# A change to a kernel

A Trainium2 kernel in raw Bass. Each change is traced through the code before it is run; then its result is given, and at the end why.

## The inputs

From the reference program:

~~~python
D_MODEL = 1024
BATCH = 1
SEQ = 256
DEPTH = 2
GRID_W = 64
N_MEM = 256
HEAD_DIM = 64
N_MIXERS = 4
MIXER_WIDTH = D_MODEL // N_MIXERS
MIXER_HEADS = MIXER_WIDTH // HEAD_DIM
D_MIX = N_MIXERS * MIXER_WIDTH
NA_KH_MAX = 8
NA_KW = 16
NA_QCB = 16
NA_KCB = 32
RET_CHUNK = 128
ROPE_BASE = 10000.0
POOL_WINDOWS = (2, 4, 8, 16)
POOL_GROUP = MIXER_WIDTH // 4
GDN_CHUNK = 64
CONV_K = 4
MEM_HEADS = 4
MEM_HEAD_DIM = D_MODEL // MEM_HEADS
N_GROUPS = 4
EXPERTS_PER_GROUP = 8
N_EXPERTS = N_GROUPS * EXPERTS_PER_GROUP
TOP_K = 2
D_EXPERT = D_MODEL // 2
MOE_BLOCK = 128
EPS = 1e-6
F32 = jnp.float32
IN_SPLITS = (3 * MIXER_WIDTH, 7 * MIXER_WIDTH, 8 * MIXER_WIDTH, 12 * MIXER_WIDTH)
P_IN = 12 * MIXER_WIDTH + 4 * MIXER_HEADS
kernel_name = 'hybrid_parallel_heads_encoder'
_drawn_inputs = setup_inputs
def setup_inputs(seed: int = 0) -> dict:
    key = jax.random.key(seed)
    k = jax.random.split(key, 28)
    L, D, W, H = DEPTH, D_MODEL, MIXER_WIDTH, MIXER_HEADS
    def nrm(i, shape, scale):
        return jax.random.normal(k[i], shape, F32) * scale
    def gain(i, shape):
        return 1.0 + 0.05 * jax.random.normal(k[i], shape, F32)
    dt = jnp.exp(jax.random.uniform(k[10], (L, 2, H), F32, math.log(1e-3), math.log(1e-1)))
    return {
        'x': nrm(0, (BATCH, SEQ, D), 1.0),
        'mem': nrm(1, (BATCH, N_MEM, D), 1.0),
        'mix_norm_g': gain(2, (L, D)),
        'w_in': nrm(3, (L, D, P_IN), D ** -0.5),
        'na_rpb': nrm(4, (L, H, 2 * NA_KH_MAX - 1, 2 * NA_KW - 1), 0.1),
        'ret_norm_g': gain(5, (L, W)),
        'pool_w': nrm(6, (L, len(POOL_WINDOWS), POOL_GROUP, POOL_GROUP), POOL_GROUP ** -0.5),
        'pool_scale': gain(7, (L, W)),
        'gdn_conv_w': nrm(8, (L, CONV_K, 3 * W), CONV_K ** -0.5),
        'gdn_a_log': jnp.log(jax.random.uniform(k[9], (L, 2, H), F32, 1.0, 16.0)),
        'gdn_dt_bias': dt + jnp.log(-jnp.expm1(-dt)),
        'gdn_norm_g': gain(11, (L, HEAD_DIM)),
        'w_out': nrm(12, (L, D_MIX, D), D_MIX ** -0.5),
        'mem_q_norm_g': gain(13, (L, D)),
        'mem_kv_norm_g': gain(14, (L, D)),
        'mem_w_q': nrm(15, (L, D, D), D ** -0.5),
        'mem_w_k': nrm(16, (L, D, D), D ** -0.5),
        'mem_w_v': nrm(17, (L, D, D), D ** -0.5),
        'mem_w_o': nrm(18, (L, D, D), D ** -0.5),
        'ffn_norm_g': gain(19, (L, D)),
        'w_group': nrm(20, (L, D, N_GROUPS), D ** -0.5),
        'b_group': nrm(21, (L, N_GROUPS), 0.01),
        'w_router': nrm(22, (L, D, N_EXPERTS), D ** -0.5),
        'b_router': nrm(23, (L, N_EXPERTS), 0.01),
        'w_gate': nrm(24, (L, N_EXPERTS, D, D_EXPERT), D ** -0.5),
        'w_up': nrm(25, (L, N_EXPERTS, D, D_EXPERT), D ** -0.5),
        'w_down': nrm(26, (L, N_EXPERTS, D_EXPERT, D), D_EXPERT ** -0.5),
        'final_norm_g': gain(27, (D,)),
    }
def setup_inputs(seed=0):
    import zlib
    import numpy as np
    out = dict(_drawn_inputs(seed))
    spreads = {}
    factors = {'na_rpb': 3.076, 'mem_q_norm_g': 2.876, 'b_group': 8.0, 'b_router': 3.359}
    for name, (base, spread) in spreads.items():
        noise = np.random.default_rng([zlib.crc32(name.encode()), seed]).standard_normal(out[name].shape)
        drawn = base * np.exp(spread * noise) if base else spread * noise
        out[name] = jnp.asarray(drawn.astype(out[name].dtype))
    for name, factor in factors.items():
        out[name] = (out[name] * factor).astype(out[name].dtype)
    return out
~~~

## The kernel

This version passes the check below. Parts that the changes do not touch are left out, as marked.

~~~python
from contextlib import ExitStack
import numpy as np
import concourse.bass as bass
from concourse import mybir
F32 = mybir.dt.float32
I32 = mybir.dt.int32
U32 = mybir.dt.uint32
ALU = mybir.AluOpType
ACT = mybir.ActivationFunctionType
AX = mybir.AxisListType.X
P = 128
D = 1024
T = 256
TT = T // P
DC = D // P
DEPTH = 2
GRID_W = 64
ROWS = T // GRID_W
HD = 64
NH = 4
W = NH * HD
RPB_H, RPB_W = 15, 31
NE = 32
EPG = 8
NG = 4
DE = 512
CHUNK = 64
LEVELS = 6
QUAD = 4
SLOTS = 32
NQ = NE // QUAD
NSLOT = 4
ESLOT = 6
P_IN = 12 * W + 4 * NH
EPS = 1e-6
POOL_WINDOWS = (2, 4, 8, 16)
NEG = -1e30
PV_A, PQ_B, PK_B, PV_B, PG_B, PU_C, PG_D, PAB = 0, 256, 512, 768, 1024, 1280, 1536, 1792
PW = PAB + 4 * NH
CONSTS = {}
# ... lines 41 to 46 left out
NCONST = _at
def constant_tables():
    c = np.zeros((P, NCONST), np.float32)
    def put(name, value):
        at, width = CONSTS[name]
        c[:, at:at + width] = np.asarray(value, np.float32).reshape(P, width)
# ... lines 53 to 70 left out
    inv = np.float32(10000.0) ** (-np.arange(HD // 2, dtype=np.float32) / np.float32(HD // 2))
# ... lines 72 to 83 left out
    decay = np.stack([np.where(diff >= 0, np.exp(lg[h] * np.maximum(diff, 0)),
                               np.exp(lg[::-1][h] * np.maximum(-diff, 0))) for h in range(NH)]) * HD ** -0.5
# ... lines 86 to 93 left out
def encoder(nc, a, out, taps):
    ctx = ExitStack()
    with ctx:
        sb = lambda name, shape, dt=F32: ctx.enter_context(nc.sbuf_tensor(name, shape, dt))
        def wide(ap, n):
            return ap.rearrange("p (k o) -> p k o", o=1).to_broadcast([ap.shape[0], ap.shape[1], n])
        def again(ap, n):
            return ap.rearrange("p (o k) -> p o k", o=1).to_broadcast([ap.shape[0], n, ap.shape[1]])
# ... lines 102 to 104 left out
        xnT = sb("xnT", [P, DC, T])
        rpb = sb("rpb", [P, 2048])
        m1, m2, m3, m4 = (sb(f"m{k}", [P, 2048]) for k in (1, 2, 3, 4))
# ... lines 108 to 132 left out
        def c(name):
            at, width = CONSTS[name]
            return const[:, at:at + width]
        ident, anti, ones, blocks, before = c("ident"), c("anti"), c("ones"), c("blocks"), c("before")
# ... lines 137 to 145 left out
        bias = rpb[:, :].rearrange("p (t h k) -> p t h k", t=TT, h=NH)
        rot1 = m4[:, 0:1024].rearrange("p (t k) -> p t k", t=TT)
        rot2 = m4[:, 1024:2048].rearrange("p (t k) -> p t k", t=TT)
        bqkT = m3[:, 0:1024].rearrange("p (c t) -> p c t", c=4)
        retS = xn[:, :, :].rearrange("p t (u k) -> p (t u) k", k=512)
        ret_o = m4[:, 0:512]
        ret_s = m4[:, 512:1024]
        diffT = m3[0:HD, 1024:2048].rearrange("p (g t) -> p g t", g=4)
        units = lambda m: m.rearrange("p (u k) -> p u k", k=P)
        decay, lT, inv, invT = (units(m[:, :]) for m in (m1, m2, m3, m4))
        low = units(xn[:, :, :].rearrange("p t k -> p (t k)"))
        prod = units(rpb[:, :])
        qkv = conv_in[:, :, :].rearrange("p c t -> p (c t)")[:, 0:TT * 768].rearrange("p (t k) -> p t k", t=TT)
        qkT = xnT
        wT = m2[:, 0:1024].rearrange("p (d t f k) -> p d t f k", d=2, t=TT, f=2)
        qdT = m2[:, 1024:2048].rearrange("p (d t f k) -> p d t f k", d=2, t=TT, f=2)
        uval = m3[:, 0:1024].rearrange("p (u k) -> p u k", k=HD)
        decays = tables[:, 0:2048].rearrange("p (h k) -> p h k", h=NH)
        pools = tables[:, 2048:4096].rearrange("p (g s t) -> p g s t", g=4, s=TT)
        vbeta, kdec, kstate, qdec = (tables[:, 1024 * k:1024 * (k + 1)].rearrange("p (u k) -> p u k", k=HD) for k in range(4))
        xnf = xn[:, :, :].rearrange("p t k -> p (t k)")
        gdn_o = xnf[:, 1024:2048]
        state = small[:, 0:256].rearrange("p (d f e) -> p d f e", d=2, f=2)
        vnew = small[:, 256:512].rearrange("p (a f e) -> p a f e", a=2, f=2)
# ... lines 170 to 193 left out
        bank = [ctx.enter_context(nc.psum_tensor(f"bank{k}", [P, 512], F32)) for k in range(8)]
        sem = lambda name: ctx.enter_context(nc.semaphore(name))
# ... lines 196 to 201 left out
        mixer_sems = []
        def lsem(name):
            s = sem(name)
            mixer_sems.append(s)
            return s
        def esem(name):
            s = sem(name)
            layer_sems.append(s)
            return s
# ... lines 211 to 214 left out
        tables_in = lsem("tables_in")
        vec_full, vec_evac, act_full, act_evac = lsem("vec_full"), lsem("vec_evac"), lsem("act_full"), lsem("act_evac")
        vec_step, act_step, pool_step = lsem("vec_step"), lsem("act_step"), lsem("pool_step")
        squares, means, rstds, normed = lsem("squares"), lsem("means"), lsem("rstds"), lsem("normed")
        maxed, exped, probs_ready = lsem("maxed"), lsem("exped"), lsem("probs_ready")
        rotated, ret_silu, ret_var, ret_rstd, ret_done = lsem("rotated"), lsem("ret_silu"), lsem("ret_var"), lsem("ret_rstd"), lsem("ret_done")
        conved, conv_silu, qk_sums, qk_rstd, qk_ready = lsem("conved"), lsem("conv_silu"), lsem("qk_sums"), lsem("qk_rstd"), lsem("qk_ready")
        gate_in, gate_exp, gate_in2, gate_ln, g_ready = lsem("gate_in"), lsem("gate_exp"), lsem("gate_in2"), lsem("gate_ln"), lsem("g_ready")
        gdiff, gexp, dec_exp, dec_masked, low_ready = lsem("gdiff"), lsem("gexp"), lsem("dec_exp"), lsem("dec_masked"), lsem("low_ready")
        lT_ready, inv0_ready, scaled, vnew_ready = lsem("lT_ready"), lsem("inv0_ready"), lsem("scaled"), lsem("vnew_ready")
        state_ready, gdn_var, gdn_rstd, gdn_silu, gdn_done = lsem("state_ready"), lsem("gdn_var"), lsem("gdn_rstd"), lsem("gdn_silu"), lsem("gdn_done")
        r_max, r_exp, ind_ready, np_ready = lsem("r_max"), lsem("r_exp"), lsem("ind_ready"), lsem("np_ready")
        sel_built, sel_turned, selwT_ready, x_added = esem("sel_built"), esem("sel_turned"), esem("selwT_ready"), esem("x_added")
        gathered, xg_ready = [esem(f"gathered{k}") for k in range(2)], [esem(f"xg_ready{k}") for k in range(2)]
        gate_full, up_full, silu_ready, hid_ready = esem("gate_full"), esem("up_full"), esem("silu_ready"), esem("hid_ready")
        hid_turned, hidT_ready, y_full = esem("hid_turned"), esem("hidT_ready"), [esem(f"y_full{k}") for k in range(2)]
        y_ready, scattered = [esem(f"y_ready{k}") for k in range(2)], [esem(f"scattered{k}") for k in range(4)]
        units_free = esem("units_free")
        layer_done, quad_ready = esem("layer_done"), esem("quad_ready")
        ranks_moved = esem("ranks_moved")
        PRE_UNITS = 16
        slot = lambda n: n % NSLOT
        U_DQK, U_DVG, U_TOK, U_AQK, U_MK, U_MV, U_OUT, U_MQ, U_MO = 0, 1, 2, 5, 6, 8, 10, 12, 14
        last_reader = {}
        done = {}
        filled = {}
# ... lines 241 to 244 left out
        def _(pe):
            pe.wait_ge(const_in, 16)
            pe.wait_ge(preset, 2)
            with pe.Fori(0, DEPTH) as l:
# ... lines 249 to 251 left out
                def fill(r):
                    n = count[r]
                    if n >= 4:
                        pe.wait_ge(evac[r], n - 3)
                    return bank[(0 if r == "v" else 4) + n % 4]
                def end(r, mm, name=None, units=()):
                    mm.then_inc(full[r], 1)
                    count[r] += 1
                    if name:
                        done[name] = (evac[r], count[r])
                        filled[name] = (full[r], count[r])
                    for u in units:
                        last_reader[u] = (full[r], count[r])
                def need(name):
                    pe.wait_ge(*done[name])
                def unit(n):
                    if n < NSLOT:
                        pe.wait_ge(first_in[n], 16 * l + 16)
                    else:
                        pe.wait_ge(unit_in[slot(n)], 16 * (n // NSLOT))
                def turn_x(name, src, k):
                    pe.wait_ge(normed, 2 * (k + 1))
                    for t in range(TT):
                        for g in range(2):
                            b = fill("v")
                            for q in range(4):
                                mm = pe.transpose(b[:, q * P:(q + 1) * P], src[:, t, (4 * g + q) * P:(4 * g + q + 1) * P], ident)
                            end("v", mm, name)
                def feature_major(n, f, rhsT, r, name):
                    w = ring3(n, 512)
                    b = fill(r)
                    for q in range(2):
                        for ch in range(DC):
                            mm = pe.matmul(b[:, q * T:(q + 1) * T], w[:, ch, (f + q) * P:(f + q + 1) * P], rhsT[:, ch, :],
                                           start=ch == 0, stop=ch == DC - 1)
                    end(r, mm, name, (n,))
                def token_major(n, t, lhsT, r, name):
                    w = ring3(n, 512)
                    b = fill(r)
                    for ch in range(DC):
                        mm = pe.matmul(b[:, :], lhsT[:, ch, t * P:(t + 1) * P], w[:, ch, :], start=ch == 0, stop=ch == DC - 1)
                    end(r, mm, name, (n,))
                def memory_keys(n, f):
                    need("memT")
                    unit(U_MK + n)
                    feature_major(U_MK + n, f, memT, "a", "memK")
                def memory_values(n, t):
                    unit(U_MV + n)
                    token_major(U_MV + n, t, memT, "a", "memV")
                def turn_probs(k):
                    for h in range(NH):
                        pe.wait_ge(probs_ready, NH * k + h + 1)
                        b = fill("a")
                        for kc in range(2):
                            for t in range(TT):
                                mm = pe.transpose(b[:, (2 * kc + t) * P:(2 * kc + t + 1) * P], prob[:, h, t, kc * P:(kc + 1) * P], ident)
                        end("a", mm, f"probT{k}{h}")
# ... lines 309 to 455 left out
                    for t in range(TT):
                        mm = pe.transpose(b[:, f * T + t * P:f * T + (t + 1) * P], ret_o[:, t * W + f * P:t * W + (f + 1) * P], ident)
                end("v", mm, "yB")
                memory_keys(1, 0)
                for q in range(4):
                    pe.wait_ge(inv0_ready, q + 1)
                    b = fill("a")
                    for k in range(4):
                        mm = pe.transpose(b[:, k * P:(k + 1) * P], invT[:, 4 * q + k, :], ident)
                    end("a", mm, f"inv{q}")
                    done[f"inv0{q}"] = done[f"inv{q}"]
                for n in range(1, LEVELS):
                    pe.wait_ge(low_ready, 2 * n)
                    for q in range(4):
                        need(f"inv{q}")
                        b = fill("a")
                        for k in range(4):
                            u = 4 * q + k
                            mm = pe.matmul(b[:, k * P:(k + 1) * P], low[:, u, :], inv[:, u, :], start=True, stop=True)
                        end("a", mm, f"prod{q}")
                        if q == 3:
                            filled[f"low_used{n}"] = filled["prod3"]
                    for q in range(4):
                        need(f"prod{q}")
                        if n > 1:
                            need(f"invT{q}")
                        if n < LEVELS - 1:
                            b = fill("v")
                            for k in range(4):
                                u = 4 * q + k
                                mm = pe.matmul(b[:, k * P:(k + 1) * P], invT[:, u, :], prod[:, u, :], start=True, stop=True)
                            end("v", mm, f"inv{q}")
                        b = fill("v")
                        for k in range(4):
                            u = 4 * q + k
                            mm = pe.matmul(b[:, k * P:(k + 1) * P], prod[:, u, :], invT[:, u, :], start=True, stop=True)
                        end("v", mm, f"invT{q}")
                pe.wait_ge(scaled, 4)
                for d in range(2):
                    b = fill("a")
                    for t in range(TT):
                        for f in range(2):
                            u0 = (2 * d + t) * NH + 2 * f
                            mm = pe.transpose(b[:, (2 * t + f) * P:(2 * t + f + 1) * P],
                                              qdec[:, u0:u0 + 2, :].rearrange("p u k -> p (u k)"), ident)
                    end("a", mm, "qdT")
                need("invT3")
                for d in range(2):
                    b = fill("a")
                    for k in range(8):
                        u = 8 * d + k
                        mm = pe.matmul(b[:, k * HD:(k + 1) * HD], invT[:, u, :], vbeta[:, u, :], start=True, stop=True)
                    end("a", mm, "uval")
                for d in range(2):
                    b = fill("a")
                    for par in range(2):
# ... lines 512 to 518 left out
                for s in range(4):
                    where = [(d, (s if d == 0 else 3 - s) // 2, (s if d == 0 else 3 - s) % 2) for d in range(2)]
                    if s:
# ... lines 522 to 530 left out
                        for par in range(2):
# ... lines 532 to 537 left out
                            end("a", mm, f"gdn_q{s}")
                    pe.wait_ge(vnew_ready, 4 * (s + 1))
                    if s < 3:
                        for d, t, hf in where:
# ... lines 542 to 624 left out
                    def unit(n):
                        pe.wait_ge(expert_in[n % ESLOT], 16 * (n // ESLOT + 1) + 16 * (12 // ESLOT) * use)
                        return ring[:, n % ESLOT, :].rearrange("p (e k) -> p e k", e=QUAD)
# ... lines 628 to 679 left out
        def _(v):
# ... lines 681 to 686 left out
            with v.Fori(0, DEPTH) as l:
                n_own = [0]
                n_in = [0]
                def own(ins):
                    n_own[0] += 1
                    ins.then_inc(vec_step, 1)
                    v.wait_ge(vec_step, n_own[0])
                def take():
                    v.wait_ge(vec_full, n_in[0] + 1)
                    return bank[n_in[0] % 4]
                def taken(ins):
                    n_in[0] += 1
                    ins.then_inc(vec_evac, 1)
                    v.wait_ge(vec_evac, n_in[0])
                def norm(src, dst, k):
                    v.wait_ge(squares, 2 * (k + 1))
                    v.tensor_scalar(ss[:, k, 2:4], ss[:, k, 0:2], 1.0 / D, EPS, ALU.mult, ALU.add).then_inc(means, 1)
                    v.wait_ge(rstds, k + 1)
                    for t in range(TT):
                        v.tensor_scalar(dst[:, t, :], src[:, t, :], rstd[:, k, t:t + 1], None, ALU.mult).then_inc(normed, 1)
                def take_turned(dstT, k):
                    for t in range(TT):
                        for g in range(2):
                            b = take()
                            taken(v.tensor_tensor(dstT[:, 4 * g:4 * g + 4, t * P:(t + 1) * P], b[:, :].rearrange("p (c k) -> p c k", c=4),
                                                  wide(gains[:, k, 4 * g:4 * g + 4], P), ALU.mult))
                mx = dsm[:, 240:248].rearrange("p (h t) -> p h t", t=TT)
                def scores(mask):
                    for h in range(NH):
                        b = take()
                        bv = b[:, :].rearrange("p (t k) -> p t k", t=TT)
                        if mask:
                            taken(v.tensor_tensor(prob[:, h], bv, again(c("band"), TT), ALU.add))
                        else:
                            taken(v.tensor_copy(prob[:, h], bv))
                        own(v.tensor_reduce(mx[:, h, :], prob[:, h], AX, ALU.max))
                        v.tensor_scalar(mx[:, h, :], mx[:, h, :], -1.0, None, ALU.mult).then_inc(maxed, 1)
                def weights(k):
                    for h in range(NH):
                        v.wait_ge(exped, 2 * (NH * k + h + 1))
                        own(v.reciprocal(stat[:, 2 * h:2 * h + 2], stat2[:, 2 * h:2 * h + 2]))
                        v.tensor_tensor(prob[:, h], prob[:, h], wide(stat[:, 2 * h:2 * h + 2], T), ALU.mult).then_inc(probs_ready, 1)
# ... lines 729 to 739 left out
                for k in range(4):
                    for ch in range(6):
# ... lines 742 to 746 left out
                        if k < 3:
                            n_own[0] += 1
                            ins.then_inc(vec_step, 1)
                        else:
                            ins.then_inc(conved, 1)
                        if k < 3 and ch == 5:
                            v.wait_ge(vec_step, n_own[0])
                for t in range(TT):
                    v.wait_ge(*done[f"gate{t}"])
                ab = projv[:, :, PAB:PAB + 16]
                t16 = lambda k: dcol(k).rearrange("p (t u) -> p t u", t=TT)
# ... lines 758 to 774 left out
                for n in range(2):
                    v.wait_ge(*done[f"tok{n}0"])
                for t in range(TT):
                    src = projv[:, t, PQ_B:PQ_B + 512].rearrange("p (h k) -> p h k", k=HD)
# ... lines 779 to 806 left out
                weights(0)
                v.wait_ge(*filled["probT03"])
                gc4 = unit_col(GC)
                for d in range(2):
# ... lines 811 to 822 left out
                taken(v.tensor_copy(ret_o, b[:, :]))
                o3 = ret_o.rearrange("p (u k) -> p u k", k=HD)
                s3 = ret_s.rearrange("p (u k) -> p u k", k=HD)
                own(v.tensor_reduce(stat[:, 0:8], o3, AX, ALU.add))
                own(v.tensor_scalar(stat[:, 0:8], stat[:, 0:8], 1.0 / HD, None, ALU.mult))
                own(v.tensor_tensor(o3, o3, wide(stat[:, 0:8], HD), ALU.subtract))
                own(v.tensor_tensor(s3, o3, o3, ALU.mult))
                own(v.tensor_reduce(stat[:, 0:8], s3, AX, ALU.add))
                v.tensor_scalar(stat[:, 8:16], stat[:, 0:8], 1.0 / HD, EPS, ALU.mult, ALU.add).then_inc(ret_var, 1)
                v.wait_ge(dec_masked, 4)
                v.wait_ge(*filled["probT03"])
                for par in range(2):
                    b = take()
                    for d in range(2):
                        u0 = (2 * d + par) * 4
                        ins = v.tensor_tensor(lT[:, u0:u0 + 4, :], b[:, :].rearrange("p (u k) -> p u k", u=4), decay[:, u0:u0 + 4, :], ALU.mult)
                    taken(ins)
                for par in range(2):
                    b = take()
# ... lines 842 to 857 left out
                for q in range(4):
                    d = q // 2
                    o = invT[:, 4 * q:4 * q + 4, :]
                    own(v.tensor_tensor(o, lT[:, 4 * q:4 * q + 4, :], again(level[:, 0, d, :], 4), ALU.mult))
                    v.tensor_tensor(o, again(ident, 4), o, ALU.subtract).then_inc(inv0_ready, 1)
                b4, e4, s4 = unit_col(BETA), unit_col(EGC), unit_col(ESL)
                be4 = unit_col(T0)
                def scale_rows(dst, w, col):
                    for d in range(2):
                        for par in range(2):
                            for t in range(TT):
                                u0 = ((2 * d + par) * TT + t) * 2
                                v4 = qkv[:, t, :].rearrange("p (w f a k) -> p w a f k", w=3, f=2, a=2)
                                ins = v.tensor_tensor(dst[:, u0:u0 + 2, :], v4[:, w, par], wide(col[:, t, d, par::2], HD), ALU.mult)
                    ins.then_inc(scaled, 1)
                for n in range(1, LEVELS):
                    for q in range(4):
                        for m in ((inv, invT) if n < LEVELS - 1 else (invT,)):
                            if n == 1 and m is inv:
                                v.wait_ge(*done[f"inv0{q}"])
                            b = take()
                            o = m[:, 4 * q:4 * q + 4, :]
                            taken(v.tensor_tensor(o, o, b[:, :].rearrange("p (u k) -> p u k", u=4), ALU.subtract))
                    if n == 1:
                        v.wait_ge(gexp, 3)
                        v.wait_ge(*filled["diffT"])
                        own(v.tensor_tensor(dcol(T0), dcol(BETA), dcol(EGC), ALU.mult))
                        scale_rows(vbeta, 2, b4)
                    if n == 2:
                        scale_rows(kdec, 1, be4)
                    if n == 3:
                        scale_rows(kstate, 1, s4)
                        for d in range(2):
                            for t in range(TT):
                                ins = v.tensor_tensor(qdec[:, (2 * d + t) * NH:(2 * d + t + 1) * NH, :], qkv[:, t, 0:W].rearrange("p (h k) -> p h k", h=NH),
                                                      wide(e4[:, t, d, :], HD), ALU.mult)
                        ins.then_inc(scaled, 1)
                v.wait_ge(*done["uval"])
                ov = gdn_o.rearrange("p (d t f a e) -> p d t a f e", d=2, t=TT, f=2, a=2)
                u6 = uval.rearrange("p (d a t f) e -> p d a t f e", d=2, a=2, t=TT)
                for s in range(4):
                    where = [(d, (s if d == 0 else 3 - s) // 2, (s if d == 0 else 3 - s) % 2) for d in range(2)]
                    for par in range(2):
                        if s:
                            b = take()
                        for d, t, hf in where:
                            r = slice(hf * HD, (hf + 1) * HD)
                            if s:
                                v.tensor_tensor(vnew[r, par], u6[r, d, par, t], b[r, 0:P].rearrange("p (f e) -> p f e", f=2), ALU.subtract).then_inc(vnew_ready, 1)
                            else:
                                v.tensor_copy(vnew[r, par], u6[r, d, par, t]).then_inc(vnew_ready, 1)
                        if s:
                            taken(v.tensor_copy(stat2[:, 0:1], b[:, 0:1]))
# ... lines 911 to 922 left out
                    if s:
                        v.wait_ge(*done[f"gdn_q{s}"])
                    b = take()
                    for d, t, hf in where:
# ... lines 927 to 946 left out
                def add_to_x():
                    for n in range(2):
                        for t in range(TT):
                            b = take()
                            o = x[:, t, n * 512:(n + 1) * 512]
                            taken(v.tensor_tensor(o, o, b[:, :], ALU.add))
# ... lines 953 to 1054 left out
        def _(s):
            s.wait_ge(x_in, 16)
            with s.Fori(0, DEPTH) as l:
                n_in = [0]
                def take():
                    s.wait_ge(act_full, n_in[0] + 1)
                    return bank[4 + n_in[0] % 4]
                def taken(ins):
                    n_in[0] += 1
                    ins.then_inc(act_evac, 1)
                def squares_of(src, junk, k):
                    for t in range(TT):
                        s.activation(junk[:, t, :], src[:, t, :], ACT.Square, accum_out=ss[:, k, t:t + 1]).then_inc(squares, 1)
                def exps(k):
                    for h in range(NH):
                        s.wait_ge(maxed, NH * k + h + 1)
                        for t in range(TT):
                            s.activation(prob[:, h, t, :], prob[:, h, t, :], ACT.Exp, bias=dsm[:, 240 + 2 * h + t:241 + 2 * h + t],
                                         accum_out=stat2[:, 2 * h + t:2 * h + t + 1]).then_inc(exped, 1)
                def memory_keys(n, f):
                    b = take()
                    taken(s.copy(memK[:, 4 * n + f:4 * n + f + 2, :], b[:, :].rearrange("p (c t) -> p c t", c=2)))
                def memory_values(n, t):
                    b = take()
                    taken(s.copy(memV[:, t, n * 512:(n + 1) * 512], b[:, :]))
# ... lines 1080 to 1087 left out
                for ch in range(6):
                    s.wait_ge(conved, ch + 1)
                    s.activation(convT[:, ch, :], convT[:, ch, :], ACT.Silu).then_inc(conv_silu, 1)
                s.wait_ge(*done["gate1"])
                s.activation(projv[:, :, PG_D:PG_D + W], projv[:, :, PG_D:PG_D + W], ACT.Silu).then_inc(gdn_silu, 1)
                s.wait_ge(gate_in, 1)
# ... lines 1094 to 1099 left out
                for n in range(1, 3):
                    b = take()
                    taken(s.copy(projv[:, 0, n * 512:(n + 1) * 512], b[:, :]))
                s.wait_ge(*done["tok21"])
                s.wait_ge(*done["tok20"])
                s.activation(projv[:, :, PG_B:PG_B + W], projv[:, :, PG_B:PG_B + W], ACT.Silu).then_inc(ret_silu, 1)
                b = take()
# ... lines 1107 to 1116 left out
                s.activation(dcol(ESL), dcol(T0), ACT.Exp).then_inc(gexp, 1)
                s.wait_ge(*done["gc"])
                s.activation(egl, egl, ACT.Exp).then_inc(gexp, 1)
                for h in range(NH):
# ... lines 1121 to 1127 left out
                for q in range(4):
                    s.wait_ge(vec_evac, done["gc"][1] + q + 1)
                    o = decay[:, 4 * q:4 * q + 4, :]
                    s.activation(o, o, ACT.Exp).then_inc(dec_exp, 1)
                memory_keys(0, 2)
                for f in range(2):
                    b = take()
                    taken(s.copy(diffT[:, 2 * f:2 * f + 2, :], b[0:HD, :].rearrange("p (c t) -> p c t", c=2)))
                memory_keys(1, 0)
                for q in range(4):
                    b = take()
                    taken(s.copy(inv[:, 4 * q:4 * q + 4, :], b[:, :].rearrange("p (u k) -> p u k", u=4)))
                for n in range(1, LEVELS):
                    for q in range(4):
                        b = take()
                        taken(s.copy(prod[:, 4 * q:4 * q + 4, :], b[:, :].rearrange("p (u k) -> p u k", u=4)))
                for d in range(2):
                    b = take()
                    taken(s.copy(qdT[:, d].rearrange("p t f k -> p (t f) k"), b[:, :].rearrange("p (u k) -> p u k", u=4)))
                for d in range(2):
                    b = take()
                    taken(s.copy(uval[:, 8 * d:8 * d + 8, :], b[:, :].rearrange("p (u k) -> p u k", u=8)))
                for d in range(2):
                    b = take()
                    taken(s.copy(wT[:, d].rearrange("p t f k -> p (t f) k"), b[:, :].rearrange("p (u k) -> p u k", u=4)))
# ... lines 1153 to 1164 left out
                memory_values(1, 1)
                s.wait_ge(*done["x_mix1"])
                squares_of(x, xn, 2)
                for n in range(2):
# ... lines 1169 to 1175 left out
                for h in range(NH):
                    b = take()
                    taken(s.copy(attT[:, 2 * h:2 * h + 2, :], b[:, :].rearrange("p (c t) -> p c t", c=2)))
                s.wait_ge(*done["x_mem1"])
                squares_of(x, xn, 3)
                s.wait_ge(r_max, 1)
# ... lines 1182 to 1185 left out
                def expert_pass(it):
                    s.wait_ge(sel_turned, it)
                    s.copy(selwT, bank[2][:, 0:T].rearrange("p (t k) -> p t k", t=TT)).then_inc(selwT_ready, 1)
                    s.wait_ge(gate_full, it)
                    s.activation(silu_g, bank[3][:, :], ACT.Silu).then_inc(silu_ready, 1)
                    s.wait_ge(hid_turned, it)
                    s.copy(hidT, bank[5][:, :].rearrange("p (c s) -> p c s", c=4)).then_inc(hidT_ready, 1)
                    for n in range(2):
                        s.wait_ge(y_full[n], it)
                        s.copy(y_e[:, n * 512:(n + 1) * 512], bank[6 + n][:, :]).then_inc(y_ready[n], 1)
                with s.Fori(0, rounds) as k:
                    with s.Fori(0, NQ) as q:
# ... lines 1198 to 1204 left out
        def _(g):
            g.wait_ge(preset, 2)
            g.wait_ge(const_in, 16)
            with g.Fori(0, DEPTH) as l:
                def root(k):
                    g.wait_ge(means, k + 1)
                    g.tensor_tensor(rstd[:, k, :], ss[:, k, 2:4], mhalf[:, 0:2], ALU.pow).then_inc(rstds, 1)
# ... lines 1212 to 1214 left out
                g.tensor_tensor(stat, stat2, mhalf[:], ALU.pow).then_inc(qk_rstd, 1)
                for q in range(4):
                    g.wait_ge(dec_exp, q + 1)
                    o = decay[:, 4 * q:4 * q + 4, :]
                    g.tensor_tensor(o, o, again(tri[:, q // 2, :], 4), ALU.mult).then_inc(dec_masked, 1)
                g.wait_ge(ret_var, 1)
                g.tensor_tensor(stat[:, 0:8], stat[:, 8:16], mhalf[:, 0:8], ALU.pow).then_inc(ret_rstd, 1)
                g.wait_ge(inv0_ready, 4)
                for n in range(1, LEVELS):
                    if n > 1:
                        g.wait_ge(*filled[f"low_used{n - 1}"])
                    for d in range(2):
                        g.tensor_tensor(low[:, 8 * d:8 * d + 8, :], lT[:, 8 * d:8 * d + 8, :], again(level[:, n, d, :], 8), ALU.mult).then_inc(low_ready, 1)
                g.wait_ge(gdn_var, 1)
                g.tensor_tensor(stat[:, 0:8], stat[:, 8:16], mhalf[:, 0:8], ALU.pow).then_inc(gdn_rstd, 1)
                root(2)
                root(3)
                g.drain().then_inc(layer_done, 1)
                g.wait_ge(layer_go, l + 1)
                g.sem_inc(layer_seen, 1)
            g.wait_ge(last_mean, 1)
            g.tensor_tensor(rstd[:, 0, :], ss[:, 0, 2:4], mhalf[:, 0:2], ALU.pow).then_inc(last_rstd, 1)
        @block.sync
        def _(sp):
            def unit_source(layer, n):
                names = {U_DQK: ("w_in", 2048), U_DVG: ("w_in", 2560), U_TOK: ("w_in", 512), U_TOK + 1: ("w_in", 1024),
                         U_TOK + 2: ("w_in", 1536), U_AQK: ("w_in", 0)}
                for u, name in ((U_MK, "mem_w_k"), (U_MV, "mem_w_v"), (U_OUT, "w_out"), (U_MQ, "mem_w_q"), (U_MO, "mem_w_o")):
                    names[u], names[u + 1] = (name, 0), (name, 512)
                name, lo = names[n]
                w = a[name][layer:layer + 1] if isinstance(layer, int) else a[name][bass.ds(layer, 1)]
                return w[:, :, lo:lo + 512].rearrange("l (c p) n -> p (l c) n", p=P)
            def unit_tile(n):
                return ring[:, slot(n), :].rearrange("p (c k) -> p c k", c=DC)
            sp.dma_start(x[:], a["x"].rearrange("b (t p) d -> p (b t) d", p=P)).then_inc(x_in, 16)
            sp.dma_start(const[:], a["consts"]).then_inc(const_in, 16)
            for k, name in enumerate(("mix_norm_g", "mem_q_norm_g", "mem_kv_norm_g", "ffn_norm_g", "ffn_norm_g")):
                order = "l (c p) -> p l c" if k < 4 else "l (p c) -> p l c"
                sp.dma_start(all_gains[:, k, :, :], a[name].rearrange(order, p=P), allow_slow_non_contiguous=True).then_inc(gains_in, 16)
            for n in range(NSLOT):
                sp.dma_start(unit_tile(n), unit_source(0, n)).then_inc(first_in[n], 16)
            with sp.Fori(0, DEPTH) as l:
                lay = lambda name: a[name][bass.ds(l, 1)]
                n_par = [0]
                def param(dst, src):
                    sp.dma_start(dst, src, allow_slow_non_contiguous=True).then_inc(params_in, 16)
                    n_par[0] += 1
                sp.dma_start(mem_tok, a["mem"].rearrange("b (t p) d -> p (b t) d", p=P)).then_inc(mem_in, 16)
# ... lines 1263 to 1285 left out
                def expert_unit(n, first):
                    name, k = (("w_gate", n), ("w_up", n - 4), ("w_down", n - 8))[n // 4]
                    rows_of = a[name].rearrange("l e (p c) f -> (l e) p (c f)", p=P)[bass.ds(first, QUAD)]
                    sp.dma_start(ring[:, n % ESLOT, :].rearrange("p (e k) -> p e k", e=QUAD),
                                 rows_of[:, :, 1024 * k:1024 * (k + 1)].rearrange("e p k -> p e k")).then_inc(expert_in[n % ESLOT], 16)
                RELEASE = (1, 2, 3, 4, 4, 5, 6, 7, 7, 8, 9, 10)
                def units(q, lo, hi, released):
                    first = sp.snap(l * NE + QUAD * q)
                    for n in range(lo, hi):
                        sp.wait_ge(units_free, released + RELEASE[(n + 12 - ESLOT) % 12])
                        if n == lo or n % 4 == 0:
                            sp.sem_inc(pass_seen, 1)
                        expert_unit(n, first)
                for n in range(NSLOT, PRE_UNITS):
                    if n == U_MO:
                        sp.wait_ge(*filled["yD"])
                        expert_unit(4, l * NE)
                    sp.wait_ge(*last_reader[n - NSLOT])
                    sp.dma_start(unit_tile(n), unit_source(l, n)).then_inc(unit_in[slot(n)], 16)
                for n in (0, 1, 5, 2, 3):
                    if n == 5:
                        sp.wait_ge(*filled["mem_scores"])
                    else:
                        sp.wait_ge(*last_reader[PRE_UNITS - NSLOT + n])
# ... lines 1310 to 1337 left out
N_PARAMS = 16
_INS = ("x", "mem", "mix_norm_g", "w_in", "na_rpb", "ret_norm_g", "pool_w", "pool_scale", "gdn_conv_w", "gdn_a_log", "gdn_dt_bias",
        "gdn_norm_g", "w_out", "mem_q_norm_g", "mem_kv_norm_g", "mem_w_q", "mem_w_k", "mem_w_v", "mem_w_o", "ffn_norm_g", "w_group",
        "b_group", "w_router", "b_router", "w_gate", "w_up", "w_down", "final_norm_g")
def kernel(**inputs):
    import concourse.bacc as _bacc
    from concourse.bass_utils import run_bass_kernel_spmd as _run
    nc = _bacc.Bacc("TRN2", target_bir_lowering=False, num_devices=1)
    small_tables, big_tables = constant_tables()
    arrays = {name: np.ascontiguousarray(inputs[name]) for name in _INS}
    arrays["consts"], arrays["big_consts"] = small_tables, big_tables
    a = {name: nc.dram_tensor(f"in_{name}", v.shape, F32, kind="ExternalInput").ap() for name, v in arrays.items()}
    out = nc.dram_tensor("out_0", (1, T, D), F32, kind="ExternalOutput").ap()
    encoder(nc, a, out, {})
    r = _run(nc, [{f"in_{name}": v for name, v in arrays.items()}], core_ids=[0])
    return r.results[0]["out_0"]
~~~

## The check

Each version is built for the chip and then run in the instruction-level simulator with its race detector on. The run must end, and the outputs must be finite and agree with the reference within bounds. A version can fail by a data race, a semaphore race, a deadlock, NaN or inf, wrong values, a read of memory that it has not written, or a refusal by the build. The simulator fills memory that was never written with NaN and refuses most reads of bytes that still belong to an earlier tile.

## Change 1, to the kernel above

~~~diff
--- before.py
+++ after.py
@@ -152,11 +152,15 @@
         ret_s = m4[:, 512:1024]
         diffT = m3[0:HD, 1024:2048].rearrange("p (g t) -> p g t", g=4)
         units = lambda m: m.rearrange("p (u k) -> p u k", k=P)
-        decay, lT, inv, invT = (units(m[:, :]) for m in (m1, m2, m3, m4))
+        decay, lT, invT = (units(m[:, :]) for m in (m1, m2, m4))
         low = units(xn[:, :, :].rearrange("p t k -> p (t k)"))
         prod = units(rpb[:, :])
         qkv = conv_in[:, :, :].rearrange("p c t -> p (c t)")[:, 0:TT * 768].rearrange("p (t k) -> p t k", t=TT)
         qkT = xnT
+        dense = lambda m: m.rearrange("p (u k) -> p u k", k=CHUNK)
+        inv_d, invT_d = dense(m3[:, 0:1024]), dense(m3[:, 1024:2048])
+        prod_d = dense(xnT[:, 0:4, :].rearrange("p c t -> p (c t)"))
+        half = [slice(hf * CHUNK, (hf + 1) * CHUNK) for hf in range(2)]
         wT = m2[:, 0:1024].rearrange("p (d t f k) -> p d t f k", d=2, t=TT, f=2)
         qdT = m2[:, 1024:2048].rearrange("p (d t f k) -> p d t f k", d=2, t=TT, f=2)
         uval = m3[:, 0:1024].rearrange("p (u k) -> p u k", k=HD)
@@ -221,7 +225,7 @@
         conved, conv_silu, qk_sums, qk_rstd, qk_ready = lsem("conved"), lsem("conv_silu"), lsem("qk_sums"), lsem("qk_rstd"), lsem("qk_ready")
         gate_in, gate_exp, gate_in2, gate_ln, g_ready = lsem("gate_in"), lsem("gate_exp"), lsem("gate_in2"), lsem("gate_ln"), lsem("g_ready")
         gdiff, gexp, dec_exp, dec_masked, low_ready = lsem("gdiff"), lsem("gexp"), lsem("dec_exp"), lsem("dec_masked"), lsem("low_ready")
-        lT_ready, inv0_ready, scaled, vnew_ready = lsem("lT_ready"), lsem("inv0_ready"), lsem("scaled"), lsem("vnew_ready")
+        prod_zeros, invT_ready, prod_dense, inv0_ready, scaled, vnew_ready = lsem("prod_zeros"), lsem("invT_ready"), lsem("prod_dense"),  lsem("inv0_ready"), lsem("scaled"), lsem("vnew_ready")
         state_ready, gdn_var, gdn_rstd, gdn_silu, gdn_done = lsem("state_ready"), lsem("gdn_var"), lsem("gdn_rstd"), lsem("gdn_silu"), lsem("gdn_done")
         r_max, r_exp, ind_ready, np_ready = lsem("r_max"), lsem("r_exp"), lsem("ind_ready"), lsem("np_ready")
         sel_built, sel_turned, selwT_ready, x_added = esem("sel_built"), esem("sel_turned"), esem("selwT_ready"), esem("x_added")
@@ -462,34 +466,30 @@
                     b = fill("a")
                     for k in range(4):
                         mm = pe.transpose(b[:, k * P:(k + 1) * P], invT[:, 4 * q + k, :], ident)
-                    end("a", mm, f"inv{q}")
-                    done[f"inv0{q}"] = done[f"inv{q}"]
+                    end("a", mm, f"inv{q // 2}")
+                done["inv00"], done["inv01"] = done["inv0"], done["inv1"]
+                pe.wait_ge(prod_zeros, 2)
+                def product(out, d, left, right):
+                    for k in range(8):
+                        mm = pe.matmul(out[:, k * CHUNK:(k + 1) * CHUNK], left[:, 8 * d + k, :], right[:, 8 * d + k, :], start=True, stop=True)
+                    return mm
                 for n in range(1, LEVELS):
-                    pe.wait_ge(low_ready, 2 * n)
-                    for q in range(4):
-                        need(f"inv{q}")
+                    for d in range(2):
+                        pe.wait_ge(low_ready, 2 * (n - 1) + d + 1)
+                        need(f"inv{d}")
                         b = fill("a")
-                        for k in range(4):
-                            u = 4 * q + k
-                            mm = pe.matmul(b[:, k * P:(k + 1) * P], low[:, u, :], inv[:, u, :], start=True, stop=True)
-                        end("a", mm, f"prod{q}")
-                        if q == 3:
-                            filled[f"low_used{n}"] = filled["prod3"]
-                    for q in range(4):
-                        need(f"prod{q}")
-                        if n > 1:
-                            need(f"invT{q}")
+                        end("a", product(b, d, low, inv_d), f"prod{d}")
+                        filled[f"low_used{n}{d}"] = filled[f"prod{d}"]
+                    for d in range(2):
                         if n < LEVELS - 1:
+                            pe.wait_ge(prod_dense, 2 * (n - 1) + d + 1)
+                            pe.wait_ge(invT_ready, 2 * (n - 1) + d + 1)
                             b = fill("v")
-                            for k in range(4):
-                                u = 4 * q + k
-                                mm = pe.matmul(b[:, k * P:(k + 1) * P], invT[:, u, :], prod[:, u, :], start=True, stop=True)
-                            end("v", mm, f"inv{q}")
+                            end("v", product(b, d, invT, prod_d), f"inv{d}")
+                        need(f"prod{d}")
+                        pe.wait_ge(invT_ready, 2 * (n - 1) + d + 1)
                         b = fill("v")
-                        for k in range(4):
-                            u = 4 * q + k
-                            mm = pe.matmul(b[:, k * P:(k + 1) * P], prod[:, u, :], invT[:, u, :], start=True, stop=True)
-                        end("v", mm, f"invT{q}")
+                        end("v", product(b, d, prod, invT_d))
                 pe.wait_ge(scaled, 4)
                 for d in range(2):
                     b = fill("a")
@@ -499,7 +499,7 @@
                             mm = pe.transpose(b[:, (2 * t + f) * P:(2 * t + f + 1) * P],
                                               qdec[:, u0:u0 + 2, :].rearrange("p u k -> p (u k)"), ident)
                     end("a", mm, "qdT")
-                need("invT3")
+                pe.wait_ge(invT_ready, 2 * LEVELS)
                 for d in range(2):
                     b = fill("a")
                     for k in range(8):
@@ -829,6 +829,8 @@
                 own(v.tensor_tensor(s3, o3, o3, ALU.mult))
                 own(v.tensor_reduce(stat[:, 0:8], s3, AX, ALU.add))
                 v.tensor_scalar(stat[:, 8:16], stat[:, 0:8], 1.0 / HD, EPS, ALU.mult, ALU.add).then_inc(ret_var, 1)
+                for h, other in (half, half[::-1]):
+                    v.memset(prod[h, :, other], 0.0).then_inc(prod_zeros, 1)
                 v.wait_ge(dec_masked, 4)
                 v.wait_ge(*filled["probT03"])
                 for par in range(2):
@@ -870,14 +872,27 @@
                                 v4 = qkv[:, t, :].rearrange("p (w f a k) -> p w a f k", w=3, f=2, a=2)
                                 ins = v.tensor_tensor(dst[:, u0:u0 + 2, :], v4[:, w, par], wide(col[:, t, d, par::2], HD), ALU.mult)
                     ins.then_inc(scaled, 1)
+                v.wait_ge(inv0_ready, 4)
+                for d in range(2):
+                    for h in half:
+                        ins = v.tensor_copy(invT_d[h, 8 * d:8 * d + 8, :], invT[h, 8 * d:8 * d + 8, h])
+                    ins.then_inc(invT_ready, 1)
                 for n in range(1, LEVELS):
-                    for q in range(4):
-                        for m in ((inv, invT) if n < LEVELS - 1 else (invT,)):
-                            if n == 1 and m is inv:
-                                v.wait_ge(*done[f"inv0{q}"])
+                    for d in range(2):
+                        u8 = slice(8 * d, 8 * d + 8)
+                        if n < LEVELS - 1:
+                            if n == 1:
+                                v.wait_ge(*done[f"inv0{d}"])
                             b = take()
-                            o = m[:, 4 * q:4 * q + 4, :]
-                            taken(v.tensor_tensor(o, o, b[:, :].rearrange("p (u k) -> p u k", u=4), ALU.subtract))
+                            taken(v.tensor_tensor(inv_d[:, u8, :], inv_d[:, u8, :], b[:, :].rearrange("p (u k) -> p u k", u=8), ALU.subtract))
+                        b = take()
+                        bv = b[:, :].rearrange("p (u k) -> p u k", u=8)
+                        for h in half:
+                            ins = v.tensor_tensor(invT[h, u8, h], invT_d[h, u8, :], bv[h], ALU.subtract)
+                        if n < LEVELS - 1:
+                            ins = v.tensor_tensor(invT_d[:, u8, :], invT_d[:, u8, :], bv, ALU.subtract)
+                        taken(ins)
+                        v.sem_inc(invT_ready, 1)
                     if n == 1:
                         v.wait_ge(gexp, 3)
                         v.wait_ge(*filled["diffT"])
@@ -1136,11 +1151,18 @@
                 memory_keys(1, 0)
                 for q in range(4):
                     b = take()
-                    taken(s.copy(inv[:, 4 * q:4 * q + 4, :], b[:, :].rearrange("p (u k) -> p u k", u=4)))
+                    for h in half:
+                        ins = s.copy(inv_d[h, 4 * q:4 * q + 4, :], b[h, :].rearrange("p (u k) -> p u k", u=4)[:, :, h])
+                    taken(ins)
                 for n in range(1, LEVELS):
-                    for q in range(4):
+                    for d in range(2):
                         b = take()
-                        taken(s.copy(prod[:, 4 * q:4 * q + 4, :], b[:, :].rearrange("p (u k) -> p u k", u=4)))
+                        bv = b[:, :].rearrange("p (u k) -> p u k", u=8)
+                        if n < LEVELS - 1:
+                            s.copy(prod_d[:, 8 * d:8 * d + 8, :], bv).then_inc(prod_dense, 1)
+                        for h in half:
+                            ins = s.copy(prod[h, 8 * d:8 * d + 8, h], bv[h])
+                        taken(ins)
                 for d in range(2):
                     b = take()
                     taken(s.copy(qdT[:, d].rearrange("p t f k -> p (t f) k"), b[:, :].rearrange("p (u k) -> p u k", u=4)))
@@ -1221,9 +1243,9 @@
                 g.tensor_tensor(stat[:, 0:8], stat[:, 8:16], mhalf[:, 0:8], ALU.pow).then_inc(ret_rstd, 1)
                 g.wait_ge(inv0_ready, 4)
                 for n in range(1, LEVELS):
-                    if n > 1:
-                        g.wait_ge(*filled[f"low_used{n - 1}"])
                     for d in range(2):
+                        if n > 1:
+                            g.wait_ge(*filled[f"low_used{n - 1}{d}"])
                         g.tensor_tensor(low[:, 8 * d:8 * d + 8, :], lT[:, 8 * d:8 * d + 8, :], again(level[:, n, d, :], 8), ALU.mult).then_inc(low_ready, 1)
                 g.wait_ge(gdn_var, 1)
                 g.tensor_tensor(stat[:, 0:8], stat[:, 8:16], mhalf[:, 0:8], ALU.pow).then_inc(gdn_rstd, 1)
~~~

### Trace

1. Hunks in order.
- Views: `inv` goes. `inv_d` = m3[:, 0:1024], `invT_d` = m3[:, 1024:2048], `prod_d` = first four chunks of `xnT`, each as 16 units of 64. `half` = partitions/columns 0:64 and 64:128.
- Semaphores: `lT_ready` goes; `prod_zeros`, `invT_ready`, `prod_dense` come.
- PE: level loop runs per direction d, eight 64-wide matmuls per bank; the `invT3` need becomes `invT_ready` >= 12.
- Vector: two memsets of `prod`, four copies to `invT_d`, new level updates.
- Scalar: `inv` and `prod` copies by halves, plus `prod_d`.
- GpSimd: the `low` wait is per d.

2. Shapes. `left[:, 8*d+k, :]` is [128,128], `right` is [128,64], output is 64 columns, 8*64 = 512 fp32 = one bank. The `invT`, `low` and `prod` operands must be block diagonal for the packed form to equal the old product. `low` and `invT` take that from the `level` and `tri` tables, which are left out (constant_tables). LEVELS = 6 with CHUNK = 64 agrees with levels confined to a chunk. `prod` is then made block diagonal by halves plus memset zeros.

3. Does the memset cover the right blocks? `(half, half[::-1])` unpacks to (0:64, 64:128), then (64:128, 0:64). Both off-diagonal blocks of all 16 units are zeroed, and scalar writes only `prod[h, ..., h]`. PE has `wait_ge(prod_zeros, 2)` before the first product; two increments exist. The regions are disjoint, so scalar needs no wait.

4. Does the memset hit `rpb` while `bias` is still read? `scores` adds only `band`, so the bias likely enters through PE; those lines are left out. Vector has already run `weights(0)` and, through `take()`, consumed every score bank, so any PE read feeding them has completed.

5. `invT_d` shares m3[:, 1024:2048] with `diffT`. Vector now writes it before the levels, while `v.wait_ge(*filled["diffT"])` comes only after n = 1. Is the pool matmul's read of `diffT` over? Printed PE code between `yB` and the inverse transposes holds only `memory_keys(1, 0)`; the old scalar `inv` write to the whole of m3 was ordered by PE's inverse transposes, so `diffT` readers lie before `yB`. Vector's `invT` writes cover m4[:, 0:512] = `ret_o`, the source of the `yB` transposes, so vector must have met `yB` before `inv0_ready` counts; its wait is in left-out lines 842 to 857. The Trainium skill's TensorE page says matmuls complete in program order, so meeting `yB` also covers the `diffT` matmuls. No printed line contradicts this, but the link rests partly on those lines.

6. `prod_d` over `qkT`. Scalar first writes it after taking the n = 1 product. PE issued the KK and QK products before the `invT` start: vector consumes their banks before `inv0_ready`. Later printed PE products use `qdec`, `kdec`, `vbeta` and `invT`. The projection readers of `xnT` precede `qkT`. The old contents are dead.

7. `inv_d` initial. PE transposes four units per q, named `inv0` (q = 0,1) and `inv1` (q = 2,3); the later assignment keeps the larger count. Scalar writes `inv_d[h, 4q:4q+4]` from `b[h,:]` columns h of each 128 block: exactly the diagonal blocks. PE `need("inv0")` waits for both q copies. `m3[:, 0:1024]` was part of old `inv`, so earlier users stay ordered.

8. `invT_ready`. Vector waits `inv0_ready` 4 on its own increments before copying `invT`, so the read after write is covered. Copies give 2; each of 5 levels adds 2: total 12 = 2*LEVELS. PE at n = 1, d = 0 waits 1, d = 1 waits 2; n = 3 waits 5, 6; n = 5 waits 9, 10. Could `sem_inc` meet the wait for 2 before the d = 1 copy finishes? `taken(ins)` waits for a later instruction of the strict-FIFO vector queue first, so the copy's increment is already made.

9. Vector's read of `invT_d` at n = 1. Same-engine read after write needs a semaphore, per the Trainium skill's VectorE page. The first take for d comes from a PE product that waited `invT_ready` d+1, so the ordering passes through PE. At n >= 2 `taken` on the last instruction, the `invT_d` update itself, is waited. Inside one update both `invT` halves read the old `invT_d` before the in-place subtract; that is the right value for both.

10. Bank order. "v": PE fills inv then invT for d = 0, then d = 1; at n = 5 only invT. Vector takes in the same order, 4*4+2 = 18 on both sides. "a": PE 2 per level, 10; scalar 2 per level, 10. The rotation by count stays aligned.

11. `prod_dense`. Scalar increments for n = 1..4, total 8; PE waits up to 2*3+1+1 = 8. At n = 5 neither side uses it. PE reads `prod` after `need(f"prod{d}")`, the evacuation count of the last half copy. Overwriting at n+1 follows a take of a PE product issued after all level-n reads. This closes both `prod` and `prod_d`.

12. `inv_d` overwritten by vector while PE reads? Its update takes a bank filled after the `low` product. Next level `need("inv{d}")` is the vector evacuation. `invT` is written only after the take of the product issued after `invT` was read as stationary. Good.

13. GpSimd `low`. n = 2, d = 0 waits `low_used10`, the fill of PE's only reader of that half. PE at n = 2, d = 0 waits `low_ready` 3, d = 1 waits 4; n = 5 ends at 10. The `qdT` overwrite of `lT` still follows 10.

14. Cycles? n = 1: PE product, scalar copies, PE inv product needing only `invT_ready` d+1, vector take. Vector's `filled["diffT"]` and `gexp` waits lie behind it. At n = 2 PE's `low` product for d needs vector's evacuation of that d, and the second loop stands behind both. `uval` over `inv_d` follows `invT_ready` 12 and PE's n = 5 reads. No loop.

15. Operand rules. Half slices start at partition 0 or 64 on both sides, vector updates have one PSUM input, fp32 throughout. Eight `start=True` matmuls clear bits, not data, and nothing accumulates. Two more semaphores net; the total is not printed. Uses of `lT_ready`, old `inv` or old names in left-out lines cannot be seen.

16. Forecast: no fault follows from the printed lines. The riskiest access is the early `invT_d` write over `diffT`, closed by vector meeting `yB` before it writes `invT` over `ret_o`. The next is `prod_d` over `qkT`, closed by `inv0_ready` and PE order. The version should pass.

Verdict before the run: it passes the check (chance of passing: 82 in 100).

### Result

The version failed with a data race.

~~~text
RaceCondition: Single-core race (core 0)
WRITE(m3) without proper synchronization with prior op READ(m3) which is DVE instruction #163, but this WRITE is only synchronized with DVE instructions through #162.
Prior Instruction I-1955 : DVE TensorTensor wait:S[vec_full]>=44 out=[dt.float32@m4_set:[[2048, 64], [128, 8], [1, 64]]] in=[dt.float32@m3_set+1024:[[2048, 64], [1, 512]], dt.float32@bank3_set:[[512, 64], [1, 512]]] op=AluOpType.subtract 
Current Instruction I-1957 : DVE TensorTensor out=[dt.float32@m3_set+1024:[[2048, 128], [1, 512]]] in=[dt.float32@m3_set+1024:[[2048, 128], [1, 512]], dt.float32@bank3_set:[[512, 128], [1, 512]]] op=AluOpType.subtract  update:S[vec_evac]++1
~~~

## Trying a fix

The message puts both accesses on DVE. Instruction I-1955, which is #163, reads m3+1024, 512 wide on 64 partitions, into m4: the first `invT[h, u8, h]` subtract for d = 0. I-1957 writes the same 512 columns on 128 partitions: the in-place `invT_d` subtract, synchronized only through #162. The added `for h in half` loop issues both `invT` subtracts and then this write with no wait between; the wait in `taken(ins)` comes after it. Step 9 looked only at the value order and took issue order as enough. The second half's read has the same gap. A repair can make vector wait for the last half read before the write. `own(ins)` there covers both reads through in-order completion. Levels 1 to 4 and both d share the line; n = 5 has no such write.

~~~diff
--- before.py
+++ after.py
@@ -891,4 +891,5 @@
                             ins = v.tensor_tensor(invT[h, u8, h], invT_d[h, u8, :], bv[h], ALU.subtract)
                         if n < LEVELS - 1:
+                            own(ins)
                             ins = v.tensor_tensor(invT_d[:, u8, :], invT_d[:, u8, :], bv, ALU.subtract)
                         taken(ins)
~~~

The last half subtract now increments `vec_step`, and vector waits for its count before writing `invT_d`, so both reads are complete. `own` keeps its own running count, eight more per layer, and `vec_evac` still advances once per bank. The wait is on vector's own earlier instruction, so it adds no cycle. The remaining risk is a later hazard hidden by this stop, chiefly in left-out reuse of `xnT` or `m3`, or a left-out fixed count on `vec_step`. Chance of passing: 86 in 100.

The patched version passed the check.

The passing run confirms that one added completion wait closes the reported race and that nothing behind it fails; the patched version was not run on a chip. The patch cures the fault: both reads of the old tile must finish before it is overwritten. It gives up only the chance for the overwrite to follow the half subtracts without a wait. The packed levels stay, and the printed code shows no other place to mend.

## Why change 1 failed

The rule comes from the message: in this check a compute instruction's write must be known to follow the completion of an earlier compute instruction's read of the same bytes, even when both sit on one engine's queue. Before the change, each level update read and wrote `o` in a single instruction followed by `taken`, so no such pair existed.

Harm on a chip is unclear. The Trainium skill's VectorE page measures a same-engine read going stale after a write, which is the opposite order.

The trace in hindsight. Step 9 went wrong: "both `invT` halves read the old `invT_d` before the in-place subtract; that is the right value for both." It took program order on the Vector queue as completed order. It had just quoted the page's rule for read-after-write, and did not ask about the opposite hazard. The printed code showed the gap: the half instructions carry neither `then_inc` nor `own(...)`.

Step 16 said that no fault follows from the printed lines, which was false: both accesses of the reported pair are printed. It ranked the `diffT` and `qkT` overlays as riskiest and never weighed this place. Step 6 also names `kdec` among printed PE operands; the later printed PE products use `qdec`, `invT` and `vbeta`, not `kdec`. The recounts in steps 8, 10 and 11 hold.

To carry over. When a raw kernel's single in-place update is split into several instructions on one engine, check each overwrite for an earlier read of the same bytes, and find the completion wait between the two. FIFO order alone did not satisfy this race detector.
